# A change to a kernel

A Trainium2 kernel in raw Bass. Each change is traced through the code before it is run; then its result is given, and at the end why.

## The inputs

From the reference program:

~~~python
D_MODEL = 1024
BATCH = 1
SEQ = 2048
DEPTH = 1
N_META = 16
EXPAND = 2
D_MIX = EXPAND * D_MODEL
POOL_WINDOWS = (2, 4, 8, 16)
N_POOL_GROUPS = len(POOL_WINDOWS)
D_POOL = D_MIX // 4
POOL_GROUP = D_POOL // N_POOL_GROUPS
MAX_WINDOW = max(POOL_WINDOWS)
D_SSM = D_MIX - D_POOL
SSM_HEAD_DIM = 64
N_SSM_HEADS = D_SSM // SSM_HEAD_DIM
N_SSM_GROUPS = 4
HEADS_PER_GROUP = N_SSM_HEADS // N_SSM_GROUPS
D_STATE = 128
CONV_WIDTH = 4
CHUNK = 128
D_XBC = D_SSM + 2 * N_SSM_GROUPS * D_STATE
D_IN_PROJ = D_POOL + D_SSM + D_XBC + N_SSM_HEADS
META_PAD = (-N_META) % CHUNK
D_FF = 4 * D_MODEL
EPS = 1e-5
kernel_name = "hymba_pool_ssd_hybrid"
_drawn_inputs = setup_inputs
def setup_inputs(seed: int = 0) -> dict:
    key = jax.random.key(seed)
    ks = jax.random.split(key, 20)
    f32 = jnp.float32
    nrm = lambda k, shape, s: jax.random.normal(k, shape, f32) * s
    dt0 = jnp.exp(jax.random.uniform(ks[8], (DEPTH, N_SSM_HEADS), f32, np.log(1e-3), np.log(1e-1)))
    return {
        "x": nrm(ks[0], (BATCH, SEQ, D_MODEL), 1.0),
        "meta": nrm(ks[1], (N_META, D_MODEL), 1.0),
        "norm_mix_w": 1.0 + nrm(ks[2], (DEPTH, D_MODEL), 0.05),
        "w_in": nrm(ks[3], (DEPTH, D_MODEL, D_IN_PROJ), D_MODEL ** -0.5),
        "pool_w": nrm(ks[4], (DEPTH, N_POOL_GROUPS, POOL_GROUP, POOL_GROUP), POOL_GROUP ** -0.5),
        "pool_scale": 1.0 + nrm(ks[5], (DEPTH, D_POOL), 0.1),
        "conv_w": nrm(ks[6], (DEPTH, CONV_WIDTH, D_XBC), CONV_WIDTH ** -0.5),
        "conv_b": nrm(ks[7], (DEPTH, D_XBC), 0.02),
        "dt_bias": dt0 + jnp.log(-jnp.expm1(-dt0)),
        "a_log": jnp.log(jax.random.uniform(ks[9], (DEPTH, N_SSM_HEADS), f32, 1.0, 16.0)),
        "d_skip": 1.0 + nrm(ks[10], (DEPTH, N_SSM_HEADS), 0.1),
        "ssm_norm_w": 1.0 + nrm(ks[11], (DEPTH, D_SSM), 0.05),
        "w_out": nrm(ks[12], (DEPTH, D_MIX, D_MODEL), D_MIX ** -0.5),
        "norm_ffn_w": 1.0 + nrm(ks[13], (DEPTH, D_MODEL), 0.05),
        "w_ff1": nrm(ks[14], (DEPTH, D_MODEL, D_FF), D_MODEL ** -0.5),
        "w_ff2": nrm(ks[15], (DEPTH, D_FF, D_MODEL), D_FF ** -0.5),
        "norm_f_w": 1.0 + nrm(ks[16], (D_MODEL,), 0.05),
    }
def setup_inputs(seed=0):
    import zlib
    import numpy as np
    out = dict(_drawn_inputs(seed))
    spreads = {}
    factors = {'meta': 2.752, 'conv_b': 2.846}
    for name, (base, spread) in spreads.items():
        noise = np.random.default_rng([zlib.crc32(name.encode()), seed]).standard_normal(out[name].shape)
        drawn = base * np.exp(spread * noise) if base else spread * noise
        out[name] = __import__('jax').numpy.asarray(drawn.astype(out[name].dtype))
    for name, factor in factors.items():
        out[name] = (out[name] * factor).astype(out[name].dtype)
    return out
~~~

## The kernel

This version passes the check below. Parts that the changes do not touch are left out, as marked.

~~~python
from contextlib import ExitStack
import concourse.bass as bass
from concourse import mybir
P = 128
D_MODEL, SEQ, N_META = 1024, 2048, 16
D_POOL, D_SSM, HEAD = 512, 1536, 64
GROUPS, HEADS_PER_GROUP = 4, 6
HEADS = GROUPS * HEADS_PER_GROUP
GW = HEADS_PER_GROUP * HEAD
D_FF = 4096
EPS = 1e-5
FAR = -1e30
# ... lines 13 to 16 left out
TB = 512
BLOCKS = SEQ // TB
CH = TB // P
# ... lines 20 to 29 left out
PAIRS = D_FF // (2 * P)
FIRST = (1, 6, 2, 7, 5, 4, 3)
SECOND = (2, 1, 6, 7, 5, 3, 4)
LEFT = {1: "11", 6: "s2", 2: "12", 7: "s3", 5: "s1", 4: "22", 3: "s4"}
RIGHT = {1: "11", 6: "t2", 2: "21", 7: "t3", 5: "t1", 4: "t4", 3: "22"}
# ... lines 35 to 37 left out
RIGHT_SUMS = ("t1", "t2", "t3", "t4")
GOES_ON = (6, 7, 3)
# ... lines 40 to 46 stand in the diff
ALU = mybir.AluOpType
ACT = mybir.ActivationFunctionType
# ... lines 49 to 51 left out
F_NORM_W, F_JUNK = CH * D_MODEL, CH * D_MODEL + 1024
class Signal:
    def __init__(self, sem, per_block, start=1):
        self.sem, self.per_block, self.start = sem, per_block, start
# ... lines 56 to 60 left out
        self.eng, self.sem, self.n = eng, sem, 0
# ... lines 62 to 77 left out
def build(nc, x, meta, norm_mix_w, w_in, pool_w, pool_scale, conv_w, conv_b, dt_bias, a_log,
          d_skip, ssm_norm_w, w_out, norm_ffn_w, w_ff1, w_ff2, norm_f_w, out):
    ctx = ExitStack()
    with ctx:
        def sb(name, shape, dt=F32):
            return ctx.enter_context(nc.sbuf_tensor(name, shape, dt))
        def sem(name):
            return ctx.enter_context(nc.semaphore(name))
# ... lines 86 to 92 left out
        h_at = nc.sbuf_base
# ... lines 94 to 106 left out
        R0 = nc.sbuf_base
# ... lines 108 to 128 left out
        wdt_lo = sb("wdt_lo", [P, KT, HEADS], F32R)
        acsT = win_tmp[0:56, 0:TB].bitcast(F32R)
        head_of = sb("head_of", [56, 8])
        in_group = sb("in_group", [56, 4])
        not_group = sb("not_group", [56, 4])
        seg_l = sb("seg_l", [120, CH, HEADS_PER_GROUP, P], F32R)
        seg_s = sb("seg_s", [120, 2, TB], F32R)
        NB = CH * HEADS
        dtb = sb("dtb", [P, HEADS])
        dsk = sb("dsk", [P, HEADS])
# ... lines 139 to 148 left out
        def at(name, shape, offset, dt=F32):
            return nc.alloc_sbuf_tensor_at(name, shape, dt, offset=offset)
        hT = at("hT", [P, KT, TB], T_hi_at + 4 * 2048)
        h_junk = at("h_junk", [P, D_MODEL], T_lo_at + 14 * 2048)
        b23 = at("b23", [P, 2, 2, 4, TB], R0, F32R)
        stage = at("stage", [P, 2, 7, TB], R0 + 32768)
        quad = at("quad", [P, 4, 4, TB], R0 + 32768)
        t1_at = at("t1_at", [P, 4, TB], R0 + 65536)
        hT_last = [at("hT_last0", [P, 5, TB], R0 + 61440), at("hT_last1", [P, 3, TB], R0 + 51200)]
        w_sum = [at(f"w_sum{i}", [P, 4, P], R0 + o) for i, o in enumerate((73728, 75776, 71680))]
# ... lines 159 to 164 stand in the diff
        w2_raw = [pair_raw[0], at("w2_raw1", [P, 4, TB], R0 + 32768),
                  at("w2_raw2", [P, 4, TB], w_at), at("w2_raw3", [P, 4, TB], R0 + 49152),
                  at("w2_raw4", [P, 4, TB], R0 + 40960)]
        w2_sum = at("w2_sum", [P, 4, TB], w_at + 8192)
        t_raw = [third, pair_raw[1]]
        w2_first = at("w2_first", [P, 2, 4, TB], h_at, F32R)
        norm_w = at("norm_w", [P, D_MODEL], R0 + 57344)
        f_junk = at("f_junk", [P, D_MODEL], R0 + 71680)
# ... lines 173 to 179 stand in the diff
        bank += [decay_ps[:, 0, :], decay_ps[:, 1, :]]
        bank += [ctx.enter_context(nc.psum_tensor(f"bank{i}", [P, 512], F32)) for i in (6, 7)]
# ... lines 182 to 259 left out
        quad_sum_ready, b_hi, b_lo = sem("quad_sum_ready"), sem("b_hi"), sem("b_lo")
        pair_loaded = [sem(f"pair_loaded{i}") for i in range(2)]
        w1_sum, w1_hi = sem("w1_sum"), sem("w1_hi")
        w1_lo_pool, w1_lo_dve = sem("w1_lo_pool"), sem("w1_lo_dve")
        prod1 = sem("prod1")
# ... lines 265 to 279 stand in the diff
        rows_loaded, consts = sem("rows_loaded"), sem("consts")
        c_pool, c_vec, c_act, c_pe = sem("c_pool"), sem("c_vec"), sem("c_act"), sem("c_pe")
# ... lines 282 to 314 left out
        def softplus_rest(steps, rows, n, chunks, part=None):
# ... lines 316 to 336 left out
        def put(sp, N, src):
            sp.dma_start(raw[:, N % RING, :].rearrange("p (k c) -> p k c", c=src.shape[2]),
                         src).then_inc(raw_ready[N % RING], 16)
# ... lines 340 to 357 left out
        with nc.Block() as block:
            @block.sync
            def _(sp):
# ... lines 361 to 367 left out
                for src, s, r0, r1 in rows:
                    sp.dma_start(prow[r0:r1, s, :], src).then_inc(rows_loaded, 16)
# ... lines 370 to 376 left out
                for src, dst in ((dt_bias, dtb), (d_skip, dsk), (a_log, expa)):
                    sp.dma_start(dst[:, :], src[0].partition_broadcast(P)).then_inc(consts, 16)
# ... lines 379 to 458 left out
            def _(pe):
# ... lines 460 to 475 left out
                def to_features(j):
                    pe.wait_ge(m_staged, j + 1)
                    dst = m_feat if j < 4 else m_rest
# ... lines 479 to 529 left out
            def _(dve):
# ... lines 531 to 576 left out
                for k in range(KT):
# ... lines 578 to 580 left out
                    nc.vector.scalar_tensor_tensor(
                        hnT_lo[:, k, :], bank[2 + k % 2][:, :],
                        par[:, W_NMIX + k:W_NMIX + k + 1], hnT_hi[:, k, :].bitcast(F32),
                        ALU.mult, ALU.subtract).then_inc(p_lo, 1)
# ... lines 585 to 587 left out
                nc.vector.tensor_tensor(dte[0:16, 0:HEADS], bank[3][0:16, 64:64 + HEADS],
                                        acs[0:16, 0:HEADS], ALU.subtract).then_inc(c_vec, 1)
                dve.wait_ge(m_feat_ps, 1)
                steps.link(nc.vector.tensor_copy(m_pre[:, :, 3:19], m_feat))
                for k in range(4):
                    o = W_CONV + CONV_TILES * k
                    wk = par[:, o:o + TILES].unsqueeze(2).to_broadcast([P, TILES, 16])
                    dst = m_acc if k == 0 else m_tmp
# ... lines 596 to 632 left out
        LAST = BLOCKS - 1
        PROD = 7 * PAIRS
        PRODS = 2 * PROD
        def right_slot(i):
            if i < 2:
                return hnT_hi[:, 4 * i:4 * i + 4, :], hnT_lo[:, 4 * i:4 * i + 4, :]
            if i < 4:
                return b23[:, i - 2, 0, :, :], b23[:, i - 2, 1, :, :]
            return t_slot(i - 4)
# ... lines 642 to 656 left out
        def hT_quarter(half, name):
            k = 4 * (int(name[0]) - 1)
            return hT_scr[2 * half + int(name[1]) - 1, :, k:k + 4, :]
# ... lines 660 to 671 left out
        def right_source(i):
            name = RIGHT[FIRST[i]]
            if name == "t1":
                return t1_at[:, :, :]
            return quad[:, QUARTERS.index({"t2": "11", "t3": "12", "t4": "21"}.get(name, name)), :, :]
        def w2_source(q):
            c, i = divmod(q, 7)
            name = RIGHT[SECOND[i]]
# ... lines 680 to 688 stand in the diff
            return bank[4 * (p % 2) + BANK1[m]][:, :]
        QX = 4 * 7
        STEPS2 = 2 * QX
        def tile_of(x, t, name):
            th, nh = int(name[0]) - 1, int(name[1]) - 1
            return acc_th[th][:, (x % 2) * CH + t, nh * 512:(nh + 1) * 512]
# ... lines 695 to 699 left out
        def token_rows(th, half, t):
            r = (2 * half + th) * TB + t * P
            return slice(r, r + P)
# ... lines 703 to 708 left out
        with nc.Block() as block:
            @block.sync
            def _(sp):
# ... lines 712 to 727 left out
                for b in range(BLOCKS):
# ... lines 729 to 759 left out
                    for t in range(CH):
                        down_add.wait(sp, b, CH + t + 1)
                        sp.dma_start(h_scr[b * TB + t * P:b * TB + (t + 1) * P, :], h[:, t, :]
                                     ).then_inc(h_stored.sem, 16)
                def store_pair(p):
                    half, i = divmod(p, PAIRS)
                    sp.wait_ge(t_sum, 4 * (p + 1))
                    sp.dma_start(T_scr[half, i // 4, :, :, i % 4, :].rearrange("m p t -> p m t"),
                                 stage[:, p % 2, :, :]).then_inc(T_stored[p % 2], 16)
# ... lines 769 to 775 stand in the diff
                        sp.dma_start(h[:, s, :].rearrange("p (k t) -> p k t", t=TB),
# ... lines 777 to 798 stand in the diff
                        return
                    if l >= 5:
                        c0, i0 = divmod(l - 5, 4)
                        if i0 == 0:
                            sp.wait_ge(w2_sum_ready, 2 * (4 * c0 + 4))
                        else:
                            sp.wait_ge(w2_lo, 2 * (7 * c0 + (4, 3, 5)[i0 - 1]) + 2)
                    sp.dma_start(w2_raw[l % 5][:, :, :], w2_quarter(c, W2_QUARTERS[i])
                                 ).then_inc(w2_loaded[l % 5], 16)
                def t_load(x):
                    if x >= STEPS2:
                        return
                    q, half = divmod(x, 2)
                    c, i = divmod(q, 7)
                    if x >= 2:
                        sp.wait_ge(t_lo, 2 * (x - 1))
                    for s in range(2):
# ... lines 816 to 829 stand in the diff
                        sp.dma_start(hT_scr[LAST, :, 0:5, :], hT_last[0][:, :, :]
# ... lines 831 to 850 stand in the diff
                sp.wait_ge(w1_lo_dve, 3 * 2 * PAIRS)
# ... lines 852 to 878 stand in the diff
                        w2_load(4 * c + 6)
                    if half == 0 and i == 6:
                        w2_load(4 * c + 5)
                        w2_load(4 * c + 8)
                    if (c, i, half) == (3, 1, 0):
                        sp.dma_start(norm_w[:, :], norm_f_w.partition_broadcast(P)
                                     ).then_inc(wf_loaded, 16)
                for n, (x, t) in enumerate(final_tiles):
# ... lines 887 to 891 left out
            def _(pool):
                steps = Steps(pool, pool_sem)
                def inverse_root(b, dst, src, sums, nsum, count, n_out):
                    sums.wait(pool, b, nsum)
# ... lines 896 to 902 stand in the diff
                                 "t3": (q12, q22, q12), "t4": (q21, q11, q21)}[name]
                    if name == "t1":
                        pool.wait_ge(quad_loaded[0], 16)
                        pool.wait_ge(quad_loaded[1], 16)
                    if name == "t2":
                        pool.wait_ge(quad_loaded[2], 16)
                        pool.wait_ge(b_lo, 2)
                    if name == "t4":
                        pool.wait_ge(quad_loaded[3], 16)
# ... lines 912 to 921 stand in the diff
                        if b and n == 0:
                            inverse_root(b - 1, r2[:, :], ssf[:, :], h_sumsq, CH, h_rstd, CH)
# ... lines 924 to 944 left out
                    for d in range(2):
                        for u in range(8):
# ... lines 947 to 957 stand in the diff
                    if name == "s1":
# ... lines 959 to 984 left out
                def left_low(g):
# ... lines 986 to 989 left out
                    hi, lo = w1_slot(g)
                    nc.gpsimd.tensor_tensor(lo, left_source(g), hi.bitcast(F32), ALU.subtract
                                            ).then_inc(w1_lo_pool, 1)
                def bg(j, n):
                    pool.wait_ge(bg_loaded, 64 * (j + 1))
                    if n:
                        pool.wait_ge(bg_sum, 4 * j + n)
# ... lines 997 to 1010 stand in the diff
                    left_low(g)
                for g in range(PRODS):
                    p, i = divmod(g, 7)
                    left_sums_for(g + 4)
# ... lines 1015 to 1025 stand in the diff
                                 "t3": (q12, q22, q12), "t4": (w2_sum, w2_sum, q21)}[name]
                    n = 4 * c + ("t1", "t2", "t3", "t4").index(name)
                    if n:
                        pool.wait_ge(w2_sum_ready, 2 * n)
                    for x in {"t1": ("11", "12"), "t2": ("22",), "t3": (), "t4": ("21",)}[name]:
                        l = 4 * c + W2_QUARTERS.index(x)
                        pool.wait_ge(w2_loaded[l % 5], 16 * (l // 5 + 1))
                    lows = {"t1": 2, "t2": 0, "t3": 0, "t4": 3}[name]
                    if name == "t2" and c == 0:
                        pool.wait_ge(prod1, PRODS)
# ... lines 1036 to 1041 left out
                for q in range(QX):
# ... lines 1043 to 1045 left out
                    hi, lo = w2_slot(q)
                    src = w2_source(q)
# ... lines 1048 to 1061 left out
            def _(act):
                def evac(b, n):
# ... lines 1064 to 1068 left out
                    if ct is not None:
# ... lines 1070 to 1074 left out
                        hist_read.wait(act, b, sum(conv_tile(m) is not None for m in range(n + 1)))
# ... lines 1076 to 1114 left out
                def right_high(i):
                    name = RIGHT[FIRST[i]]
                    hi, lo = right_slot(i)
                    if name in RIGHT_SUMS:
                        act.wait_ge(quad_sum_ready, 2 * (RIGHT_SUMS.index(name) + 1))
                    else:
                        act.wait_ge(quad_loaded[QUARTERS.index(name)], 16)
                    if i >= 4:
                        act.wait_ge(unit_done.sem, LAST * UNITS + U_OUT + 8 + (2, 4, 6)[i - 4])
                    src = right_source(i)
                    for s in range(2):
                        k = slice(2 * s, 2 * s + 2)
                        nc.scalar.activation(hi[:, k, :], src[:, k, :], ACT.Copy).then_inc(b_hi, 1)
# ... lines 1128 to 1263 left out
                def left_high(g):
# ... lines 1265 to 1268 left out
                    if name in LEFT_SUMS:
                        act.wait_ge(w1_sum, 4 * p + LEFT_SUMS.index(name) + 1)
# ... lines 1271 to 1274 left out
                    else:
                        act.wait_ge(prod1, g - W_RING + 1)
                    hi, lo = w1_slot(g)
                    nc.scalar.activation(hi, left_source(g), ACT.Copy).then_inc(w1_hi, 1)
                def relu_square(n):
# ... lines 1280 to 1283 left out
                    src = ff[p % 2][:, {"22": 0, "12": 1, "21": 2, "11": 3}[name], :]
                    if name == "11":
                        act.wait_ge(prod1, 7 * p + 3)
                        if p >= 2:
                            act.wait_ge(sq_done, 4 * (p - 1))
                        if p == 1:
                            h_sumsq.wait(act, LAST, CH)
                        nc.scalar.activation(src, bank1(p, 2), ACT.Relu).then_inc(relu_done, 1)
                    else:
                        act.wait_ge(c_op, 6 * p + op)
                        nc.scalar.activation(src, src, ACT.Relu).then_inc(relu_done, 1)
                    if pos is None:
                        dst = src
                    else:
                        dst = stage[:, p % 2, pos, :]
                        if p >= 2:
                            act.wait_ge(T_stored[p % 2], 16 * (p // 2))
# ... lines 1301 to 1313 stand in the diff
                    hi, lo = w2_slot(q)
                    if name in RIGHT_SUMS:
                        act.wait_ge(w2_sum_ready, 2 * (4 * c + RIGHT_SUMS.index(name) + 1))
                    else:
# ... lines 1318 to 1325 stand in the diff
                        act.wait_ge(prod2, 8 * (q - 1))
                    src = w2_source(q)
                    for s in range(2):
                        k = slice(2 * s, 2 * s + 2)
                        nc.scalar.activation(hi[:, k, :], src[:, k, :], ACT.Copy).then_inc(w2_hi, 1)
                def t_high(x):
# ... lines 1332 to 1334 left out
                    if x < 3:
                        act.wait_ge(prod1, PRODS - 2 + x)
                    else:
                        act.wait_ge(prod2, 4 * (x - 2))
                    hi, lo = t_slot(x)
# ... lines 1340 to 1353 left out
                for g in range(PRODS):
# ... lines 1355 to 1359 left out
                    elif 3 <= g < 5:
                        h_scale(LAST, 2 * g - 6)
                        h_scale(LAST, 2 * g - 5)
                    elif 5 <= g < 9:
                        for k in (2 * g - 10, 2 * g - 9):
                            h_tile(LAST, k, hT_last[k // 5][:, k % 5, :], bank[6 + k % 2][:, :])
                    n = {0: 4 * p - 1, 3: 4 * p, 5: 4 * p + 1, 6: 4 * p + 2}.get(i)
# ... lines 1367 to 1374 stand in the diff
                        t_high(g - PRODS + 2)
                relu_square(8 * PAIRS - 1)
                for x in range(STEPS2):
                    q, half = divmod(x, 2)
                    if x - 1 in FINAL:
                        for t in range(CH):
                            final_sums(final_tiles.index((x - 1, t)))
# ... lines 1382 to 1387 left out
            def _(pe):
# ... lines 1389 to 1403 left out
                def down_unit(b, u, kp, bank_free):
# ... lines 1405 to 1408 left out
                    for t in range(CH):
                        if u == 0:
                            bank_free(t)
                        for kk in range(2):
                            tok = slice(t * P, (t + 1) * P)
                            hi, lo = T_hi[:, 2 * kp + kk, tok], T_lo[:, 2 * kp + kk, tok]
# ... lines 1415 to 1590 left out
                def bank_free(p, m):
# ... lines 1592 to 1597 left out
                    elif p == 0 and m in (1, 6):
                        up_evac.wait(pe, LAST, UPS)
                    elif p == 1 and m in (1, 6):
                        down_add.wait(pe, LAST, CH + 1 + BANK1[m])
                    elif p == 1:
                        hT_ready.wait(pe, LAST, KT - 1 if m == 5 else KT)
                for g in range(PRODS):
                    p, i = divmod(g, 7)
                    m = FIRST[i]
                    bank_free(p, m)
                    lows = lows_before(g + 1, "dve" if i in LOW_ON_DVE else "pool")
                    pe.wait_ge(w1_lo_dve if i in LOW_ON_DVE else w1_lo_pool, lows)
# ... lines 1610 to 1620 stand in the diff
                            mm = nc.tensor.matmul(
                                bank1(p, m), w[:, k, :], t[:, k, :],
# ... lines 1623 to 1625 left out
                    mm.then_inc(prod1, 1)
                    if (p, i) in H_AFTER:
                        for j in range(2):
                            k = 2 * H_AFTER.index((p, i)) + j
                            if k < 2:
                                down_add.wait(pe, LAST, CH + 3 + k)
                            else:
                                hT_ready.wait(pe, LAST, k - 1)
                            h_transposes(LAST, k, bank[6 + j])
                for x in range(STEPS2):
                    q, half = divmod(x, 2)
# ... lines 1637 to 1660 left out
            def _(dve):
# ... lines 1662 to 1676 left out
                def finish(b, n):
# ... lines 1678 to 1702 left out
                    for lev in range(i + 1):
                        sh = 1 << lev
                        lo = first + sh
# ... lines 1706 to 1708 left out
                        else:
                            dst = bufs[lev]
# ... lines 1711 to 1716 left out
                def norm_low(b, k):
                    hn_hi.wait(dve, b, k + 1)
                    nc.vector.scalar_tensor_tensor(
                        hnT_lo[:, k, :], bank[2 + k % 2][:, :],
                        par[:, W_NMIX + k:W_NMIX + k + 1], hnT_hi[:, k, :].bitcast(F32),
                        ALU.mult, ALU.subtract).then_inc(hn_lo.sem, 1)
# ... lines 1723 to 1748 left out
                def right_low(i):
                    hi, lo = right_slot(i)
                    src = right_source(i)
                    for s in range(2):
                        k = slice(2 * s, 2 * s + 2)
                        dve.wait_ge(b_hi, 2 * i + s + 1)
                        nc.vector.tensor_tensor(lo[:, k, :], src[:, k, :], hi[:, k, :].bitcast(F32),
                                                ALU.subtract).then_inc(b_lo, 1)
                for b in range(BLOCKS):
                    for n in range(UNITS_G):
# ... lines 1759 to 1775 left out
                        if n == 7:
# ... lines 1777 to 1780 left out
                            nc.vector.tensor_tensor(dte[:, :], alast[:, :], acs[:, :],
                                                    ALU.subtract).then_inc(acs_ready.sem, 1)
# ... lines 1783 to 1840 left out
                    for i in range(4):
                        mix_hi.wait(dve, b, i + 1)
                        nc.vector.scalar_tensor_tensor(
                            T_lo[:, i, :], bank[2 + i % 2][:, :],
                            par[:, W_PSC + i:W_PSC + i + 1], T_hi[:, i, :].bitcast(F32),
                            ALU.mult, ALU.subtract).then_inc(mix_lo.sem, 1)
# ... lines 1847 to 1867 left out
                def left_low(g):
# ... lines 1869 to 1871 left out
                    hi, lo = w1_slot(g)
                    nc.vector.tensor_tensor(lo, left_source(g), hi.bitcast(F32), ALU.subtract
                                            ).then_inc(w1_lo_dve, 1)
                def c_ops(p, i):
# ... lines 1876 to 1881 left out
                    dve.wait_ge(prod1, 7 * p + i + 1)
                    if m == 1:
                        if p >= 2:
                            dve.wait_ge(t_sum, 4 * (p - 1))
                        if p == 1:
                            h_sumsq.wait(dve, LAST, CH)
# ... lines 1888 to 1902 left out
                def t_sums(p, first, last):
# ... lines 1904 to 1906 left out
                    if p == 1:
                        hT_stored.wait(dve, LAST, 32)
                    for n, (dst, a, o, op) in enumerate(((s1, c12, c22, ALU.add),
                                                         (s3, c11, c12, ALU.subtract),
                                                         (s2, s1, c11, ALU.subtract),
                                                         (s4, c21, s2, ALU.subtract))):
                        if not first <= n < last:
                            continue
                        if n >= 2:
# ... lines 1916 to 1928 stand in the diff
                    k = slice(2 * s, 2 * s + 2)
                    dve.wait_ge(t_hi, 2 * x + s + 1)
                    hi, lo = t_slot(x)
                    nc.vector.tensor_tensor(lo[:, k, :], t_raw[x % 2][:, k, :],
                                            hi[:, k, :].bitcast(F32), ALU.subtract
                                            ).then_inc(t_lo, 1)
                def accumulate(x, t):
                    q = x // 2
                    c, i = divmod(q, 7)
                    dve.wait_ge(prod2, 4 * x + t + 1)
                    if x >= 2:
                        dve.wait_ge(acc_done, 4 * (x - 2) + t + 1)
                    src = bank[4 * (x % 2) + t][:, :]
# ... lines 1942 to 1948 stand in the diff
                        else:
                            ins = nc.vector.tensor_tensor(dst, dst, src, ALU.subtract)
                        if n == len(todo) - 1:
                            ins.then_inc(acc_done, 1)
# ... lines 1953 to 1961 left out
                for g in range(PRODS):
# ... lines 1963 to 1969 stand in the diff
                        t_sums(p - 1, *((0, 2), (2, 3), (3, 4))[i - 1])
                    if g >= PRODS - 2:
# ... lines 1972 to 1980 stand in the diff
                    accumulate(x, 1)
                    t_low(x + 2, 1)
                    for t in (2, 3):
                        if x - 1 in FINAL:
                            final_scale(final_tiles.index((x - 1, t - 1)))
                        accumulate(x, t)
# ... lines 1987 to 2008 left out
~~~

## The check

Each version is built for the chip and then run in the instruction-level simulator with its race detector on. The run must end, and the outputs must be finite and agree with the reference within bounds. A version can fail by a data race, a semaphore race, a deadlock, NaN or inf, wrong values, a read of memory that it has not written, or a refusal by the build. The simulator fills memory that was never written with NaN and refuses most reads of bytes that still belong to an earlier tile.

## Change 1, to the kernel above

~~~diff
--- before.py
+++ after.py
@@ -40,7 +40,8 @@
 INTO = {1: (("11", 1),), 6: (("12", 1),), 7: (("21", 1), ("22", 1)), 5: (("22", 1),),
         3: (("12", 1),), 4: (("21", -1),), 2: (("11", 1),)}
 LOW_ON_DVE = (1, 3, 5)
-REFILL_ON_POOL = (1, 3, 5)
+REFILL_SPLIT = (1, 3, 5)
+REFILL_PLAIN = (0, 2, 4, 6)
 W_RING = 4
 F32 = mybir.dt.float32
 F32R = mybir.dt.float32r
@@ -159,6 +160,9 @@
         third = at("third", [P, 4, TB], R0 + 63488)
         refill = [h[:, 0:2, :].rearrange("p t (k c) -> p (t k) c", c=TB),
                   h[:, 2:4, :].rearrange("p t (k c) -> p (t k) c", c=TB), third]
+        bg_low = at("bg_low", [P, CH, D_MODEL], h_at, F32R)
+        third_r = at("third_r", [P, 2, D_MODEL], R0 + 63488, F32R)
+        bg_high = [third_r[:, 0, :], third_r[:, 1, :], bg_low[:, 0, :]]
         ff = [at(f"ff{i}", [P, 4, TB], (T_hi_at, T_lo_at)[i] + 12 * 2048) for i in range(2)]
         acc_th = [at("acc_th0", [P, 8, D_MODEL], hnT_at), at("acc_th1", [P, 8, D_MODEL], R0)]
         pair_raw = [at(f"pair_raw{i}", [P, 4, TB], raw_at + 8192 * i) for i in range(2)]
@@ -173,7 +177,8 @@
         f_stat = at("f_stat", [P, 2, 16], R0 + 75776)
         h_scr = nc.dram_tensor("h_scr", [SEQ, D_MODEL], F32).ap()
         hT_scr = nc.dram_tensor("hT_scr", [BLOCKS, P, KT, TB], F32).ap()
-        hn_scr = nc.dram_tensor("hn_scr", [len(RIGHT_SUMS), P, 4, TB], F32).ap()
+        t1_scr = nc.dram_tensor("t1_scr", [P, 4, TB], F32).ap()
+        hn_scr = nc.dram_tensor("hn_scr", [3, 2, P, 4, TB], F32).ap()
         T_scr = nc.dram_tensor("T_scr", [2, 4, 7, P, 4, TB], F32).ap()
         bank = [ctx.enter_context(nc.psum_tensor(f"bank{i}", [P, 512], F32)) for i in range(4)]
         decay_ps = ctx.enter_context(nc.psum_tensor("bank45", [P, 2, 512], F32))
@@ -265,15 +270,16 @@
         c_op, relu_done, sq_done, t_sum = sem("c_op"), sem("relu_done"), sem("sq_done"), sem("t_sum")
         T_stored = [sem(f"T_stored{i}") for i in range(2)]
         bg_loaded, bg_sum, bg_stored = sem("bg_loaded"), sem("bg_sum"), sem("bg_stored")
+        bg_hi, bg_lo = sem("bg_hi"), sem("bg_lo")
         refill_loaded = [sem(f"refill_loaded{i}") for i in range(3)]
-        refill_hi = sem("refill_hi")
-        refill_lo_dve, refill_lo_pool = sem("refill_lo_dve"), sem("refill_lo_pool")
+        refill_hi, refill_lo = sem("refill_hi"), sem("refill_lo")
+        split_loaded = [sem(f"split_loaded{i}") for i in range(3)]
         w2_loaded = [sem(f"w2_loaded{i}") for i in range(5)]
         w2_sum_ready, w2_hi, w2_lo = sem("w2_sum_ready"), sem("w2_hi"), sem("w2_lo")
         t_loaded = [sem(f"t_loaded{i}") for i in range(2)]
         t_hi, t_lo = sem("t_hi"), sem("t_lo")
         prod2, acc_done = sem("prod2"), sem("acc_done")
-        acc_loaded = [sem(f"acc_loaded{i}") for i in range(16)]
+        acc_loaded = [sem(f"acc_loaded{i}") for i in range(4)]
         wf_loaded = sem("wf_loaded")
         f_sumsq, f_rstd, f_out, out_stored = sem("f_sumsq"), sem("f_rstd"), sem("f_out"), sem("out_stored")
         dve_sem, pool_sem = sem("dve_step"), sem("pool_step")
@@ -680,9 +686,13 @@
             if name in ("t2", "t4"):
                 return w2_sum[:, :, :]
             return w2_quarter_at(c, {"t1": "11", "t3": "12"}.get(name, name))[:, :, :]
-        RIGHT_HIGH_AT = {(0, 4): 0, (0, 6): 1, (0, 7): 2, (1, 0): 3, (1, 2): 4, (1, 4): 5, (1, 6): 6}
+        RIGHT_SUM_AT = {(0, 4): ("t1", 0), (0, 5): ("t1", 1), (0, 6): ("t2", 0), (0, 7): ("t2", 1),
+                        (1, 0): ("t3", 0), (1, 1): ("t3", 1), (1, 3): ("t4", 0), (1, 4): ("t4", 1)}
+        RIGHT_HIGH_AT = {(0, 4): 0, (1, 0): 1, (1, 1): 2, (1, 2): 3, (1, 3): 4, (1, 5): 5, (1, 6): 6}
         def lows_before(g, where):
             return sum((i % 7 in LOW_ON_DVE) == (where == "dve") for i in range(g))
+        BG_SPLIT = ("t3", "t2", "t4")
+        SPLIT_NAMES = [RIGHT[FIRST[r]] for r in REFILL_SPLIT]
         BANK1 = {1: 0, 2: 0, 6: 1, 7: 1, 5: 2, 3: 2, 4: 3}
         H_AFTER = ((0, 4), (0, 5), (0, 6), (1, 0))
         def bank1(p, m):
@@ -769,7 +779,7 @@
                 def bg_load(j):
                     k = slice(2 * j, 2 * j + 2)
                     if j:
-                        sp.wait_ge(bg_stored, 16 * 4 * j)
+                        sp.wait_ge(bg_stored, 16 * 7 * j)
                     else:
                         hT_stored.wait(sp, LAST, 32)
                     for s, name in enumerate(QUARTERS):
@@ -777,22 +787,34 @@
                                      hT_quarter(1, name)[:, k, :]).then_inc(bg_loaded, 16)
                 def bg_store(j):
                     k = slice(2 * j, 2 * j + 2)
-                    sp.wait_ge(bg_sum, 4 * (j + 1))
-                    for s, name in enumerate(("t1", "t3", "t2", "t4")):
-                        sp.dma_start(hn_scr[RIGHT_SUMS.index(name), :, k, :],
-                                     h[:, s, :].rearrange("p (k t) -> p k t", t=TB)
+                    sp.wait_ge(bg_sum, 4 * j + 3)
+                    sp.dma_start(t1_scr[:, k, :], h[:, 0, :].rearrange("p (k t) -> p k t", t=TB)
+                                 ).then_inc(bg_stored, 16)
+                def bg_store_split(j):
+                    k = slice(2 * j, 2 * j + 2)
+                    for s, name in enumerate(BG_SPLIT):
+                        n = SPLIT_NAMES.index(name)
+                        sp.wait_ge(bg_lo, 3 * j + s + 1)
+                        sp.dma_start(hn_scr[n, 0, :, k, :],
+                                     bg_high[s].bitcast(F32).rearrange("p (k t) -> p k t", t=TB)
+                                     ).then_inc(bg_stored, 16)
+                        sp.dma_start(hn_scr[n, 1, :, k, :],
+                                     bg_low[:, s + 1, :].bitcast(F32).rearrange("p (k t) -> p k t", t=TB)
                                      ).then_inc(bg_stored, 16)
                 def refill_load(r):
                     name = RIGHT[FIRST[r]]
-                    if r == 0:
-                        sp.wait_ge(bg_stored, 16 * 4 * 2)
-                    if r >= 3:
-                        done = sum((i in REFILL_ON_POOL) for i in range(r - 2))
-                        sp.wait_ge(refill_lo_pool, 2 * done)
-                        sp.wait_ge(refill_lo_dve, 2 * (r - 2 - done))
-                    src = (hn_scr[RIGHT_SUMS.index(name)] if name in RIGHT_SUMS
-                           else hT_quarter(1, name))
-                    sp.dma_start(refill[r % 3][:, :, :], src).then_inc(refill_loaded[r % 3], 16)
+                    i = REFILL_PLAIN.index(r)
+                    if i == 0:
+                        sp.wait_ge(bg_stored, 16 * 7 * 2)
+                    if i == 3:
+                        sp.wait_ge(refill_lo, 2)
+                    src = t1_scr if name == "t1" else hT_quarter(1, name)
+                    sp.dma_start(refill[i % 3][:, :, :], src).then_inc(refill_loaded[i % 3], 16)
+                def split_load(r):
+                    i = REFILL_SPLIT.index(r)
+                    sp.wait_ge(prod1, PROD - 7 + r + 1)
+                    for j, part in enumerate(right_slot(r)):
+                        sp.dma_start(part.bitcast(F32), hn_scr[i, j]).then_inc(split_loaded[i], 16)
                 def w2_load(l):
                     c, i = divmod(l, 4)
                     if c >= 4:
@@ -816,14 +838,15 @@
                         sp.wait_ge(T_stored[s], 16 * (8 * half + 2 * c + 2))
                     sp.dma_start(t_raw[x % 2][:, :, :], T_scr[half, c, i]
                                  ).then_inc(t_loaded[x % 2], 16)
-                def acc_load(th, half, t):
-                    n = th * 8 + half * 4 + t
-                    sp.dma_start(acc_th[th][:, half * CH + t, :],
-                                 h_scr[token_rows(th, half, t), :]).then_inc(acc_loaded[n], 16)
+                def acc_load(th, half):
+                    r = (2 * half + th) * TB
+                    sp.dma_start(acc_th[th][:, half * CH:(half + 1) * CH, :],
+                                 h_scr[r:r + TB, :].rearrange("(t p) d -> p t d", p=P)
+                                 ).then_inc(acc_loaded[2 * th + half], 16)
                 for p in range(2 * PAIRS):
                     if p >= 1 and p + 1 < 2 * PAIRS:
                         load_pair(p + 1)
-                    if p >= 2:
+                    if p >= 2 and p != PAIRS:
                         store_pair(p - 2)
                     if p == 2:
                         hT_ready.wait(sp, LAST, KT)
@@ -831,20 +854,25 @@
                                      ).then_inc(hT_stored.sem, 16)
                         sp.dma_start(hT_scr[LAST, :, 5:KT, :], hT_last[1][:, :, :]
                                      ).then_inc(hT_stored.sem, 16)
-                    if p in (4, 8):
-                        bg_load(p // 4 - 1)
-                    if p in (7, 11):
-                        bg_store(p // 4 - 1)
-                    if p == 14:
-                        for r in range(3):
+                    if p in (3, 8):
+                        bg_load(p // 5)
+                    if p in (5, 10):
+                        bg_store(p // 5 - 1)
+                    if p in (7, 12):
+                        bg_store_split(p // 5 - 1)
+                    if p == PAIRS - 2:
+                        for r in REFILL_PLAIN[0:3]:
                             refill_load(r)
-                    if p == 15:
-                        for r in range(3, 7):
-                            refill_load(r)
+                    if p == PAIRS - 1:
+                        split_load(1)
+                        split_load(3)
+                        refill_load(6)
+                        store_pair(p - 1)
+                        split_load(5)
                 sp.wait_ge(w1_sum, 4 * (2 * PAIRS - 1))
                 sp.wait_ge(w1_lo_dve, 3 * (2 * PAIRS - 1))
                 w2_load(0)
-                sp.wait_ge(refill_lo_pool, 2 * len(REFILL_ON_POOL))
+                sp.wait_ge(refill_lo, 2 * len(REFILL_PLAIN))
                 t_load(0)
                 store_pair(2 * PAIRS - 2)
                 sp.wait_ge(w1_sum, 4 * 2 * PAIRS)
@@ -852,27 +880,25 @@
                 t_load(1)
                 h_stored.wait(sp, LAST, 16 * CH)
                 sp.wait_ge(prod1, PRODS - 5)
-                for t in range(CH):
-                    acc_load(0, 0, t)
+                acc_load(0, 0)
                 sp.wait_ge(T_stored[0], 16 * PAIRS)
                 w2_load(1)
+                t_load(2)
                 sp.wait_ge(prod1, PRODS)
                 w2_load(2)
-                for t in range(CH):
-                    acc_load(0, 1, t)
-                t_load(2)
+                acc_load(0, 1)
                 store_pair(2 * PAIRS - 1)
+                t_load(3)
+                sp.wait_ge(T_stored[1], 16 * PAIRS)
+                w2_load(3)
+                w2_load(4)
                 for x in range(1, STEPS2):
-                    t_load(x + 2)
+                    if x > 1:
+                        t_load(x + 2)
                     q, half = divmod(x, 2)
                     c, i = divmod(q, 7)
                     if x in (3, 4):
-                        for t in range(CH):
-                            acc_load(1, x - 3, t)
-                    if x == 2:
-                        sp.wait_ge(T_stored[1], 16 * PAIRS)
-                        w2_load(3)
-                        w2_load(4)
+                        acc_load(1, x - 3)
                     if half == 0 and i == 4:
                         w2_load(4 * c + 7)
                     if half == 0 and i == 5:
@@ -896,7 +922,7 @@
                     steps.link(nc.gpsimd.tensor_tensor(src, src, eps[:, 0:n_out], ALU.add))
                     nc.gpsimd.tensor_tensor(dst, src, neg_half[:, 0:n_out], ALU.pow
                                             ).then_inc(count.sem, 1)
-                def right_sum(name):
+                def right_sum(name, s):
                     n = RIGHT_SUMS.index(name)
                     q11, q12, q22, q21 = [quad[:, i, :, :] for i in range(4)]
                     dst, a, o = {"t1": (t1_at, q12, q11), "t2": (q11, q22, t1_at),
@@ -912,10 +938,9 @@
                         pool.wait_ge(b_lo, 6)
                     if n:
                         pool.wait_ge(quad_sum_ready, 2 * n)
-                    for s in range(2):
-                        k = slice(2 * s, 2 * s + 2)
-                        nc.gpsimd.tensor_tensor(dst[:, k, :], a[:, k, :], o[:, k, :], ALU.subtract
-                                                ).then_inc(quad_sum_ready, 1)
+                    k = slice(2 * s, 2 * s + 2)
+                    nc.gpsimd.tensor_tensor(dst[:, k, :], a[:, k, :], o[:, k, :], ALU.subtract
+                                            ).then_inc(quad_sum_ready, 1)
                 for b in range(BLOCKS):
                     N0 = b * UNITS
                     for n in range(UNITS_G):
@@ -947,11 +972,8 @@
                             low_part(pool, N0 + U_OUT + d * 8 + u + 2)
                             if b < LAST and (d, u) == (0, 5):
                                 inverse_root(b, rstd[:, :], ss[:, :], next_sumsq, CH, rstd_ready, CH)
-                            if b == LAST:
-                                name = {(0, 4): "t1", (0, 5): "t2", (0, 6): "t3", (1, 1): "t4"
-                                        }.get((d, u))
-                                if name:
-                                    right_sum(name)
+                            if b == LAST and (d, u) in RIGHT_SUM_AT:
+                                right_sum(*RIGHT_SUM_AT[d, u])
                 def left_sum(p, name):
                     a11, a12, a21, a22 = [left_quarter(p, x) for x in ("11", "12", "21", "22")]
                     s1, s2, s34 = w_sum
@@ -997,14 +1019,11 @@
                     dst, a, o = ((0, 1, 0), (1, 2, 1), (2, 2, 0), (3, 2, 3))[n]
                     nc.gpsimd.tensor_tensor(h[:, dst, :], h[:, a, :], h[:, o, :], ALU.subtract
                                             ).then_inc(bg_sum, 1)
-                def refill_low(r):
-                    pool.wait_ge(refill_hi, 2 * (r + 1))
-                    hi, lo = right_slot(r)
-                    for s in range(2):
-                        k = slice(2 * s, 2 * s + 2)
-                        nc.gpsimd.tensor_tensor(lo[:, k, :], refill[r % 3][:, k, :],
-                                                hi[:, k, :].bitcast(F32), ALU.subtract
-                                                ).then_inc(refill_lo_pool, 1)
+                def bg_lows(j, n):
+                    pool.wait_ge(bg_hi, 3 * j + n + 1)
+                    nc.gpsimd.tensor_tensor(bg_low[:, n + 1, :], h[:, n + 1, :],
+                                            bg_high[n].bitcast(F32), ALU.subtract
+                                            ).then_inc(bg_lo, 1)
                 for g in range(4):
                     left_sums_for(g)
                 for g in range(3):
@@ -1015,11 +1034,10 @@
                     left_low(g + 3)
                     if g == 2:
                         inverse_root(LAST, r2[:, :], ssf[:, :], h_sumsq, CH, h_rstd, CH)
-                    if p in (5, 6, 9, 10) and i in (2, 5):
-                        bg((p - 5) // 4, 2 * ((p - 5) % 4) + (i == 5))
-                    r = g - PROD + 5
-                    if r in REFILL_ON_POOL:
-                        refill_low(r)
+                    if p in (4, 5, 9, 10) and i in (2, 5):
+                        bg(p // 5 - (p == 5) - (p == 10), 2 * (p in (5, 10)) + (i == 5))
+                    if p in (6, 11) and i in (1, 3, 5):
+                        bg_lows(p // 6 - (p == 6), i // 2)
                 def second_sum(c, name):
                     q21, q11, q12, q22 = [w2_quarter_at(c, x) for x in W2_QUARTERS]
                     dst, a, o = {"t1": (q11, q12, q11), "t2": (w2_sum, q22, q11),
@@ -1301,13 +1319,19 @@
                     act.wait_ge(relu_done, n + 1)
                     nc.scalar.activation(dst, src, ACT.Square).then_inc(sq_done, 1)
                 def refill_high(r):
-                    act.wait_ge(refill_loaded[r % 3], 16 * (r // 3 + 1))
+                    i = REFILL_PLAIN.index(r)
+                    act.wait_ge(refill_loaded[i % 3], 16 * (i // 3 + 1))
                     act.wait_ge(prod1, PROD - 7 + r + 1)
                     hi, lo = right_slot(r)
                     for s in range(2):
                         k = slice(2 * s, 2 * s + 2)
-                        nc.scalar.activation(hi[:, k, :], refill[r % 3][:, k, :], ACT.Copy
+                        nc.scalar.activation(hi[:, k, :], refill[i % 3][:, k, :], ACT.Copy
                                              ).then_inc(refill_hi, 1)
+                def bg_highs(j, n):
+                    act.wait_ge(bg_sum, 4 * (j + 1))
+                    act.wait_ge(bg_stored, 16 * (7 * j + 1))
+                    nc.scalar.activation(bg_high[n], h[:, n + 1, :], ACT.Copy
+                                         ).then_inc(bg_hi, 1)
                 def second_high(q):
                     c, i = divmod(q, 7)
                     name = RIGHT[SECOND[i]]
@@ -1318,8 +1342,7 @@
                         l = 4 * c + W2_QUARTERS.index(name)
                         act.wait_ge(w2_loaded[l % 5], 16 * (l // 5 + 1))
                     if q == 0:
-                        act.wait_ge(refill_lo_pool, 2 * len(REFILL_ON_POOL))
-                        act.wait_ge(refill_lo_dve, 2 * (7 - len(REFILL_ON_POOL)))
+                        act.wait_ge(refill_lo, 2 * len(REFILL_PLAIN))
                     elif q == 1:
                         act.wait_ge(t_sum, 4 * 2 * PAIRS)
                     else:
@@ -1367,8 +1390,10 @@
                     if n is not None:
                         relu_square(n)
                     r = g - PROD + 6
-                    if 0 <= r < 7:
+                    if r in REFILL_PLAIN:
                         refill_high(r)
+                    if p in (6, 11) and i in (1, 2, 4):
+                        bg_highs(p // 6 - (p == 6), (1, 2, 4).index(i))
                     if g == PRODS - 4:
                         second_high(0)
                     if g >= PRODS - 2:
@@ -1610,11 +1635,10 @@
                     if p == 0:
                         pe.wait_ge(b_lo, 2 * (i + 1))
                     if p == PAIRS:
-                        on_pool = sum(j in REFILL_ON_POOL for j in range(i + 1))
-                        if i in REFILL_ON_POOL:
-                            pe.wait_ge(refill_lo_pool, 2 * on_pool)
+                        if i in REFILL_SPLIT:
+                            pe.wait_ge(split_loaded[REFILL_SPLIT.index(i)], 32)
                         else:
-                            pe.wait_ge(refill_lo_dve, 2 * (i + 1 - on_pool))
+                            pe.wait_ge(refill_lo, 2 * (REFILL_PLAIN.index(i) + 1))
                     (whi, wlo), (thi, tlo) = w1_slot(g), right_slot(i)
                     for k in range(4):
                         for j, (w, t) in enumerate(((whi, thi), (whi, tlo), (wlo, thi))):
@@ -1916,13 +1940,14 @@
                             dve.wait_ge(t_sum, 4 * p + n)
                         nc.vector.tensor_tensor(dst, a, o, op).then_inc(t_sum, 1)
                 def refill_low(r):
-                    dve.wait_ge(refill_hi, 2 * (r + 1))
+                    i = REFILL_PLAIN.index(r)
                     hi, lo = right_slot(r)
                     for s in range(2):
                         k = slice(2 * s, 2 * s + 2)
-                        nc.vector.tensor_tensor(lo[:, k, :], refill[r % 3][:, k, :],
+                        dve.wait_ge(refill_hi, 2 * i + s + 1)
+                        nc.vector.tensor_tensor(lo[:, k, :], refill[i % 3][:, k, :],
                                                 hi[:, k, :].bitcast(F32), ALU.subtract
-                                                ).then_inc(refill_lo_dve, 1)
+                                                ).then_inc(refill_lo, 1)
                 def t_low(x, s):
                     if x >= STEPS2:
                         return
@@ -1942,7 +1967,7 @@
                     todo = INTO[SECOND[i]]
                     for n, (name, sign) in enumerate(todo):
                         if q < 4:
-                            dve.wait_ge(acc_loaded[(int(name[0]) - 1) * 8 + (x % 2) * 4 + t], 16)
+                            dve.wait_ge(acc_loaded[(int(name[0]) - 1) * 2 + x % 2], 16)
                         dst = tile_of(x, t, name)
                         if sign > 0:
                             ins = nc.vector.tensor_tensor(dst, src, dst, ALU.add)
@@ -1963,7 +1988,7 @@
                     p, i = divmod(g, 7)
                     left_low(g + 3)
                     r = g - PROD + 5
-                    if 0 <= r < 7 and r not in REFILL_ON_POOL:
+                    if r in REFILL_PLAIN:
                         refill_low(r)
                     c_ops(p, i)
                     if p and i in (1, 2, 3):
@@ -1972,9 +1997,9 @@
                         t_low(g - PRODS + 2, 0)
                         t_low(g - PRODS + 2, 1)
                 for x in range(STEPS2):
-                    accumulate(x, 0)
                     if x == 0:
                         t_sums(2 * PAIRS - 1, 0, 4)
+                    accumulate(x, 0)
                     t_low(x + 2, 0)
                     if x - 1 in FINAL:
                         final_scale(final_tiles.index((x - 1, 0)))
~~~

### Trace

1. Hunks in order.
   - `REFILL_ON_POOL` becomes `REFILL_SPLIT` (1,3,5) and `REFILL_PLAIN` (0,2,4,6).
   - New aliases: `bg_low` over `h`, `third_r` over `third`, and `bg_high`.
   - DRAM: `t1_scr`, `hn_scr[3,2,...]`.
   - Semaphores: `bg_hi`, `bg_lo`, one `refill_lo`, three `split_loaded`, four `acc_loaded`.
   - Tables `RIGHT_SUM_AT` and `RIGHT_HIGH_AT`.
   - SP: `bg_load`, `bg_store`, `bg_store_split`, `refill_load`, `split_load`, `acc_load`, and the order of the pair loop and the tail.
   - Pool: half-sized `right_sum`, `bg_lows` in place of `refill_low`.
   - ACT: `refill_high`, `bg_highs`. PE: new refill waits. DVE: `refill_low`, the `acc_loaded` index, and `t_sums` of the last pair before `accumulate(0, 0)`.

2. Space of the aliases. `third_r` is 2*1024*4 = 8192 bytes, R0+63488 to R0+71680. `stage` ends at R0+61440 and `w_sum` begins at R0+71680, so neither is touched. `hT_last[0]` spans R0+61440 to 71680 and overlaps. Its reader is the `hT_stored` DMA, and `bg_load(0)` waits for 32, before every sum and therefore before `bg_highs`. No overlap is live.

3. Which name sits in which slot? The sums are `((0,1,0),(1,2,1),(2,2,0),(3,2,3))`: slot 0 = t1, 1 = t3, 2 = t2, 3 = t4. `BG_SPLIT` is ("t3","t2","t4") for slots 1, 2, 3. `SPLIT_NAMES` from FIRST[1], [3], [5] = 6, 7, 4 is t2, t3, t4. The store indexes by name and the load by position, which agree. The plain ones are 11, 21, t1, 22. Only t1 comes from `t1_scr`.

4. Trips of the background work. `bg` at p = 4, 5, 9, 10 gives j = 0, 0, 1, 1 and n = 0,1 / 2,3 each time. `bg_highs` and `bg_lows` at p = 6 give 1-1 = 0 and at 11 give 1. ACT n = 0,1,2 at i = 1,2,4; Pool n = 0,1,2 at i = 1,3,5. SP: loads at 3 (j 0) and 8 (j 1), t1 stores at 5 and 10, split stores at 7 and 12 (7//5-1 = 0, 12//5-1 = 1). All indices are right.

5. Can `bg_high[2]`, which is `h[:,0,:]`, overwrite t1 too early? ACT waits `bg_sum` 4(j+1), so sum 2 has read slot 0, and `bg_stored` 16*(7j+1). For j = 0 only the t1 store can raise it to 16, since split stores wait on `bg_lo`, which needs `bg_hi`. For j = 1 `bg_load(1)` first waited 112, so 128 is again the single t1 store. The same wait frees `third_r` from the j = 0 stores. That also answers the question of mixed increments.

6. Pool writes `bg_low[:, n+1]` over its own input after `bg_hi` 3j+n+1, so ACT has read it. Each split store waits `bg_lo` 3j+s+1, which covers the high part through ACT. `bg_load(1)` waits for 7*16 = 112 and the first refill for 224, which is every store.

7. Deadlock among these? Pool at g = 43 (p 6, i 1) has done sums for 47 and its low part for 46, then waits for ACT's trip 43. ACT there needs the t1 store, issued on SP at p = 5 after `bg_sum` 3 (Pool g = 37). SP's split stores at p = 7 come after `load_pair(8)`. At g = 47 Pool waits on ACT trip 46, which needs no later Pool work. No cycle in the printed lines. At p = 11 the shape repeats.

8. Earlier `bg_load(0)`, p = 3 rather than 4. It writes `h` after `hT_stored` 32. The transposed copies come from `h` after `h_rstd` and scaling, and `h_sumsq` precedes that. Whether the `h_scr` store's read is ordered through that chain rests on left-out lines in `h_scale`; the printed wait is the same one as before.

9. Refill. `split_load(r)` waits `prod1` 106+r, the last first-half product using slot r (g = 105+r). Values 107, 109, 111. It writes both parts, bitcast to F32, so no cast on the SP queue; the bytes were stored from F32R tiles. SP already passed 224 at p = 14. PE at g = 113, 115, 117 waits 32, two DMAs of 16.
   Plain ones: slots i%3 = 0,1,2,0. `refill_load(6)` waits `refill_lo` 2, DVE's reads of refill 0. `refill_high(6)` waits `refill_loaded[0]` 32. PE waits 2, 4, 6, 8 at i = 0, 2, 4, 6; DVE finishes r = 6 at g = 113, before 118. DVE waits `refill_hi` 2i+s+1, so 1 to 8.

10. `store_pair(14)` moves from p = 16 to p = 15. It waits `t_sum` 60, made by DVE at g = 108 (p 15, i 3). ACT's first stage write for pair 16 needs `T_stored[0]` 128 = eight even stores, 0 to 14. `split_load(5)` and `load_pair(17)` follow; Pool needs pair 17 at g = 116 and neither needs that. All 32 pairs are still stored once: 15 at p 17, 30 and 31 in the tail.

11. `right_sum` in halves: order t1, t1, t2, t2, t3, t3, t4, t4, and `quad_sum_ready` 2n is met before each name. t2 overwrites q11 after `b_lo` 2, t4 overwrites q21 after 6. ACT's right highs: t2 at (1,0) after Pool (0,7); t3 at (1,2) after (1,1); t1 at (1,3); t4 at (1,5) after (1,4). t4 at Pool (1,3) needs `right_low(2)`, whose high is ACT (1,1). The DVE call sites are left out.

12. Tail. `acc_load(0,0)` at `prod1` 219 writes the first 16384 bytes at `hnT_at`, last used by slots 0 and 1 at g = 217 and 218. `acc_loaded` index 2*th+half matches `(th)*2 + x%2`, one DMA each, rows (2*half+th)*512 + t*128. `t_load(2)` waits `t_lo` 2 and `t_load(3)` waits 4, both from the g loop. `t_load(3)` is skipped at x = 1, so none repeats. `store_pair(31)` waits `t_sum` 128; DVE now gives it before `accumulate`, needing only ACT's `relu_square(127)`. `w2_load(3)` and `(4)` write R0+49152 and R0+40960, inside `stage`; `T_stored[0]` and `[1]` at 256 free both. `second_high(0)` writes after `refill_lo` 8 = 4*2, all reads of `refill` done; `t_load(0)` reuses `third` after the same 8.

13. Weighed: no fault is found. The riskiest new access is ACT's write of `bg_high[2]` into t1's slot, closed by `act.wait_ge(bg_stored, 16 * (7 * j + 1))`; next is `split_load` into live right slots, closed by `sp.wait_ge(prod1, PROD - 7 + r + 1)`. What remains open is the unseen DVE placement of `right_low` and the ordering behind the earlier `bg_load`. The forecast is a pass.

Verdict before the run: it passes the check (chance of passing: 82 in 100).

### Result

The version passed the check.

## Why change 1 passed

A near version read memory that it had not written, or went out of bounds:

~~~text
RuntimeError: Attempt to read data for sbuf tensor stage_53 (id: 55) accessed memory that's potentially conflicting with
  - bg_high_63 (line 152, 
~~~

From that version to this one (the hunks that bear on the fault; 2 others are left out):

~~~diff
--- before.py
+++ after.py
@@ -133,5 +133,4 @@
         in_group = sb("in_group", [56, 4])
         not_group = sb("not_group", [56, 4])
-        seg_l_at = nc.sbuf_base
         seg_l = sb("seg_l", [120, CH, HEADS_PER_GROUP, P], F32R)
         seg_s = sb("seg_s", [120, 2, TB], F32R)
@@ -163,5 +162,6 @@
                   h[:, 2:4, :].rearrange("p t (k c) -> p (t k) c", c=TB), third]
         bg_low = at("bg_low", [P, CH, D_MODEL], h_at, F32R)
-        bg_high = at("bg_high", [P, 3, D_MODEL], -(-seg_l_at // 32) * 32, F32R)
+        third_r = at("third_r", [P, 2, D_MODEL], R0 + 63488, F32R)
+        bg_high = [third_r[:, 0, :], third_r[:, 1, :], bg_low[:, 0, :]]
         ff = [at(f"ff{i}", [P, 4, TB], (T_hi_at, T_lo_at)[i] + 12 * 2048) for i in range(2)]
         acc_th = [at("acc_th0", [P, 8, D_MODEL], hnT_at), at("acc_th1", [P, 8, D_MODEL], R0)]
@@ -788,12 +788,14 @@
                 def bg_store(j):
                     k = slice(2 * j, 2 * j + 2)
-                    sp.wait_ge(bg_sum, 4 * j + 1)
+                    sp.wait_ge(bg_sum, 4 * j + 3)
                     sp.dma_start(t1_scr[:, k, :], h[:, 0, :].rearrange("p (k t) -> p k t", t=TB)
                                  ).then_inc(bg_stored, 16)
+                def bg_store_split(j):
+                    k = slice(2 * j, 2 * j + 2)
                     for s, name in enumerate(BG_SPLIT):
                         n = SPLIT_NAMES.index(name)
                         sp.wait_ge(bg_lo, 3 * j + s + 1)
                         sp.dma_start(hn_scr[n, 0, :, k, :],
-                                     bg_high[:, s, :].bitcast(F32).rearrange("p (k t) -> p k t", t=TB)
+                                     bg_high[s].bitcast(F32).rearrange("p (k t) -> p k t", t=TB)
                                      ).then_inc(bg_stored, 16)
                         sp.dma_start(hn_scr[n, 1, :, k, :],
@@ -1326,7 +1330,6 @@
                 def bg_highs(j, n):
                     act.wait_ge(bg_sum, 4 * (j + 1))
-                    if j:
-                        act.wait_ge(bg_stored, 16 * 7 * j)
-                    nc.scalar.activation(bg_high[:, n, :], h[:, n + 1, :], ACT.Copy
+                    act.wait_ge(bg_stored, 16 * (7 * j + 1))
+                    nc.scalar.activation(bg_high[n], h[:, n + 1, :], ACT.Copy
                                          ).then_inc(bg_hi, 1)
                 def second_high(q):
~~~

The riskiest point is where the high parts of the three stored sums go. Here two use `third_r`, at R0+63488 up to R0+71680, and the third uses `bg_low[:, 0, :]`. `stage` is 2\*7\*512\*4 = 28672 bytes from R0+32768, ending at R0+61440, so `store_pair` never reads bytes of `bg_high`.

The near version placed a 12288-byte `bg_high` at `-(-seg_l_at // 32) * 32`. `seg_l_at` is taken after `R0 = nc.sbuf_base`, and its distance from R0 is not printed. The message supplies the overlap: a read of `stage` met bytes that `bg_high` had claimed. The deciding rule comes from the message and the check: the simulator refuses most reads through one tensor of bytes that another now owns.

Reusing slot 0 of `h` creates a new hazard with t1. It is closed by `act.wait_ge(bg_stored, 16 * (7 * j + 1))`. At j = 0 only the t1 store can supply 16. At j = 1, `bg_load(1)` has already waited for 112, so 128 is that one store. `bg_store` waits `4 * j + 3`, and ACT waits for all four sums, so slot 0 has been read.

On a chip. No chip run of this version is shown, and a pass in the simulator leaves that open.

The trace in hindsight. The forecast was right. Step 2 decided it with the end of `stage` at R0+61440 against the start at R0+63488; step 5 closed the slot-0 reuse with 16 and 128. Step 2 is incomplete: `t1_at`, R0+65536 to R0+73728, and the last 2048 bytes of `quad`, which ends at R0+65536, also overlap `third_r` and were not named; their printed readers are the last block's sums and right-hand parts, consumed before `bg_highs`. Step 8 rests on left-out lines of the scaling, and step 11 on unseen `right_low` call sites; the pass settles both for the simulator only.

To carry over. When a new buffer is laid over existing SBUF, write out its byte span against every alias of the same region and its remaining readers. When it reuses a slot that a DMA still reads, check that the completion count waited for cannot be reached without that DMA.
